# Start-up pacing of loads, first-layer operand preparation and warm-up, and a multi-engine final normalisation and store

A Trainium2 kernel in Tile, reviewed for correctness before it was run.

## The reference

~~~python
import jax, jax.numpy as jnp
from jax import lax
import numpy as np
D_MODEL = 2048
BATCH = 1
SEQ = 256
DEPTH = 2
HEAD_DIM = 128
N_RET_HEADS = 6
N_ATT_HEADS = 6
N_GMLP_GROUPS = 4
RET_WIDTH = N_RET_HEADS * HEAD_DIM
ATT_WIDTH = N_ATT_HEADS * HEAD_DIM
GMLP_WIDTH = N_GMLP_GROUPS * HEAD_DIM
MIX_WIDTH = RET_WIDTH + ATT_WIDTH + GMLP_WIDTH
IN_SPLITS = (RET_WIDTH, RET_WIDTH, RET_WIDTH, RET_WIDTH,
             ATT_WIDTH, ATT_WIDTH, ATT_WIDTH,
             GMLP_WIDTH, GMLP_WIDTH)
IN_WIDTH = sum(IN_SPLITS)
RET_CHUNK = 128
ATT_BLOCK = 128
GMLP_CHUNK = 128
DILATED_PATTERNS = ((128, 1), (512, 4), (2048, 16))
D_FF = 5632
CONV_WIDTH = 3
ROPE_BASE = 10000.0
EPS = 1e-6
NEG_INF = -1e30
kernel_name = "hybrid_retention_dilated_gmlp_trunk"
def rms_norm(x, w):
    xf = x.astype(jnp.float32)
    y = xf * lax.rsqrt(jnp.mean(xf * xf, axis=-1, keepdims=True) + EPS)
    return (y * w.astype(jnp.float32)).astype(x.dtype)
def layer_norm(x, w):
    xf = x.astype(jnp.float32)
    mu = jnp.mean(xf, axis=-1, keepdims=True)
    xc = xf - mu
    y = xc * lax.rsqrt(jnp.mean(xc * xc, axis=-1, keepdims=True) + EPS)
    return (y * w.astype(jnp.float32)).astype(x.dtype)
def rotary(x, pos):
    half = x.shape[-1] // 2
    inv_freq = ROPE_BASE ** (-jnp.arange(half, dtype=jnp.float32) / half)
    ang = pos.astype(jnp.float32)[:, None] * inv_freq[None, :]
    cos = jnp.cos(ang)[None, :, None, :]
    sin = jnp.sin(ang)[None, :, None, :]
    x1 = x[..., :half].astype(jnp.float32)
    x2 = x[..., half:].astype(jnp.float32)
    return jnp.concatenate([x1 * cos - x2 * sin, x1 * sin + x2 * cos], axis=-1)
def retention(q, k, v, pos):
    B, S, H, Dh = q.shape
    C = RET_CHUNK
    N = S // C
    q = rotary(q, pos)
    k = rotary(k, pos) * (Dh ** -0.5)
    v = v.astype(jnp.float32)
    log_g = jnp.log1p(-jnp.exp2(-5.0 - jnp.arange(H, dtype=jnp.float32)))
    idx = jnp.arange(C, dtype=jnp.float32)
    diff = idx[:, None] - idx[None, :]
    decay_in = jnp.where(diff[None] >= 0,
                         jnp.exp(jnp.maximum(diff, 0.0)[None] * log_g[:, None, None]), 0.0)
    xi = jnp.exp((idx[:, None] + 1.0) * log_g[None, :])
    zeta = jnp.exp((C - 1.0 - idx)[:, None] * log_g[None, :])
    chunk_decay = jnp.exp(C * log_g)
    qc = q.reshape(B, N, C, H, Dh)
    kc = k.reshape(B, N, C, H, Dh)
    vc = v.reshape(B, N, C, H, Dh)
    scores = jnp.einsum('bnqhd,bnkhd->bnhqk', qc, kc) * decay_in
    inner = jnp.einsum('bnhqk,bnkhe->bnqhe', scores, vc)
    upd = jnp.einsum('bnkhd,bnkhe->nbhde', kc * zeta[:, :, None], vc)
    def step(state, u):
        return chunk_decay[None, :, None, None] * state + u, state
    _, state_prev = lax.scan(step, jnp.zeros((B, H, Dh, Dh), jnp.float32), upd)
    cross = jnp.einsum('bnqhd,nbhde->bnqhe', qc * xi[:, :, None], state_prev)
    return (inner + cross).reshape(B, S, H, Dh)
def dilated_branch(q, k, v, window, dilation):
    B, S, H, Dh = q.shape
    blk = ATT_BLOCK
    steps = window // dilation
    span = dilation * blk
    s_pad = -(-S // span) * span
    L = s_pad // dilation
    nb = L // blk
    def to_blocks(t):
        t = jnp.pad(t.astype(jnp.float32), ((0, 0), (0, s_pad - S), (0, 0), (0, 0)))
        t = t.reshape(B, L, dilation, H, Dh).transpose(0, 3, 2, 1, 4)
        return t.reshape(B, H, dilation, nb, blk, Dh)
    def with_prev(t):
        prev = jnp.pad(t, ((0, 0), (0, 0), (0, 0), (1, 0), (0, 0), (0, 0)))[:, :, :, :-1]
        return jnp.concatenate([prev, t], axis=4)
    qb = to_blocks(q)
    kk = with_prev(to_blocks(k))
    vv = with_prev(to_blocks(v))
    scores = jnp.einsum('bhrnqd,bhrnkd->bhrnqk', qb, kk) * (Dh ** -0.5)
    a = jnp.arange(blk)[:, None]
    c = jnp.arange(2 * blk)[None, :]
    dist = a + blk - c
    band = (dist >= 0) & (dist <= steps)
    mask = band[None] & ((jnp.arange(nb)[:, None, None] > 0) | (c >= blk)[None])
    scores = jnp.where(mask, scores, NEG_INF)
    m = jnp.max(scores, axis=-1, keepdims=True)
    p = jnp.exp(scores - m)
    den = jnp.sum(p, axis=-1, keepdims=True)
    out = jnp.einsum('bhrnqk,bhrnkd->bhrnqd', p, vv) / den
    lse = m[..., 0] + jnp.log(den[..., 0])
    out = out.reshape(B, H, dilation, L, Dh).transpose(0, 3, 2, 1, 4).reshape(B, s_pad, H, Dh)[:, :S]
    lse = lse.reshape(B, H, dilation, L).transpose(0, 3, 2, 1).reshape(B, s_pad, H)[:, :S]
    return out, lse
def dilated_attention(q, k, v):
    outs, lses = [], []
    for window, dilation in DILATED_PATTERNS:
        o, l = dilated_branch(q, k, v, window, dilation)
        outs.append(o)
        lses.append(l)
    wts = jax.nn.softmax(jnp.stack(lses, axis=0), axis=0)
    return jnp.einsum('pbsh,pbshd->bshd', wts, jnp.stack(outs, axis=0))
def chunk_gmlp(u, v, ln_w, ws, bs):
    B, S, _ = u.shape
    C = GMLP_CHUNK
    G = N_GMLP_GROUPS
    N = S // C
    u = jax.nn.gelu(u)
    v = layer_norm(jax.nn.gelu(v), ln_w)
    tri = jnp.tril(jnp.ones((C, C), dtype=bool))
    wm = jnp.where(tri[None], ws, jnp.zeros_like(ws))
    vc = v.reshape(B, N, C, G, HEAD_DIM)
    sp = jnp.einsum('gqk,bnkgc->bnqgc', wm, vc) + bs.T[None, None, :, :, None]
    return u * sp.reshape(B, S, GMLP_WIDTH)
def conv_ffn(x, w_up, conv_w, conv_b, w_down):
    S = x.shape[1]
    h = x @ w_up
    hp = jnp.pad(h, ((0, 0), (CONV_WIDTH - 1, 0), (0, 0)))
    acc = conv_b + conv_w[0] * hp[:, 0:S]
    for j in range(1, CONV_WIDTH):
        acc = acc + conv_w[j] * hp[:, j:j + S]
    gate, val = jnp.split(acc, 2, axis=-1)
    return (jax.nn.silu(gate) * val) @ w_down
def hybrid_layer(x, pos, norm1_w, w_in, ret_norm_w, att_norm_w, gmlp_ln_w, gmlp_ws, gmlp_bs,
                 gmlp_out_w, w_out, norm2_w, w_up, conv_w, conv_b, w_down):
    B, S, _ = x.shape
    h = rms_norm(x, norm1_w)
    proj = h @ w_in
    offsets = [int(o) for o in np.cumsum(IN_SPLITS)[:-1]]
    rq, rk, rv, rg, aq, ak, av, gu, gv = jnp.split(proj, offsets, axis=-1)
    def heads(t):
        return t.reshape(B, S, -1, HEAD_DIM)
    ret = retention(heads(rq), heads(rk), heads(rv), pos)
    ret = rms_norm(ret, ret_norm_w.reshape(N_RET_HEADS, HEAD_DIM)).reshape(B, S, RET_WIDTH)
    ret = jax.nn.silu(rg.astype(jnp.float32)) * ret
    att = dilated_attention(heads(aq), heads(ak), heads(av)).reshape(B, S, ATT_WIDTH)
    att = rms_norm(att, att_norm_w)
    gm = rms_norm(chunk_gmlp(gu, gv, gmlp_ln_w, gmlp_ws, gmlp_bs), gmlp_out_w)
    mixed = jnp.concatenate([ret.astype(x.dtype), att.astype(x.dtype), gm.astype(x.dtype)], axis=-1)
    x = x + mixed @ w_out
    x = x + conv_ffn(rms_norm(x, norm2_w), w_up, conv_w, conv_b, w_down)
    return x
def setup_inputs(seed: int = 0) -> dict:
    key = jax.random.key(seed)
    ks = jax.random.split(key, 16)
    f32 = jnp.float32
    def gain(k, shape):
        return 1.0 + 0.02 * jax.random.normal(k, shape, f32)
    return {
        "x": jax.random.normal(ks[0], (BATCH, SEQ, D_MODEL), f32),
        "norm1_w": gain(ks[1], (DEPTH, D_MODEL)),
        "w_in": jax.random.normal(ks[2], (DEPTH, D_MODEL, IN_WIDTH), f32) * D_MODEL ** -0.5,
        "ret_norm_w": gain(ks[3], (DEPTH, RET_WIDTH)),
        "att_norm_w": gain(ks[4], (DEPTH, ATT_WIDTH)),
        "gmlp_ln_w": gain(ks[5], (DEPTH, GMLP_WIDTH)),
        "gmlp_ws": jax.random.normal(ks[6], (DEPTH, N_GMLP_GROUPS, GMLP_CHUNK, GMLP_CHUNK), f32) * GMLP_CHUNK ** -0.5,
        "gmlp_bs": 1.0 + 0.01 * jax.random.normal(ks[7], (DEPTH, N_GMLP_GROUPS, GMLP_CHUNK), f32),
        "gmlp_out_w": gain(ks[8], (DEPTH, GMLP_WIDTH)),
        "w_out": jax.random.normal(ks[9], (DEPTH, MIX_WIDTH, D_MODEL), f32) * MIX_WIDTH ** -0.5,
        "norm2_w": gain(ks[10], (DEPTH, D_MODEL)),
        "w_up": jax.random.normal(ks[11], (DEPTH, D_MODEL, 2 * D_FF), f32) * D_MODEL ** -0.5,
        "conv_w": jax.random.normal(ks[12], (DEPTH, CONV_WIDTH, 2 * D_FF), f32) * CONV_WIDTH ** -0.5,
        "conv_b": 0.01 * jax.random.normal(ks[13], (DEPTH, 2 * D_FF), f32),
        "w_down": jax.random.normal(ks[14], (DEPTH, D_FF, D_MODEL), f32) * D_FF ** -0.5,
        "final_norm_w": gain(ks[15], (D_MODEL,)),
    }
def reference(x, norm1_w, w_in, ret_norm_w, att_norm_w, gmlp_ln_w, gmlp_ws, gmlp_bs, gmlp_out_w,
              w_out, norm2_w, w_up, conv_w, conv_b, w_down, final_norm_w):
    pos = jnp.arange(x.shape[1], dtype=jnp.int32)
    for l in range(DEPTH):
        x = hybrid_layer(x, pos, norm1_w[l], w_in[l], ret_norm_w[l], att_norm_w[l], gmlp_ln_w[l],
                         gmlp_ws[l], gmlp_bs[l], gmlp_out_w[l], w_out[l], norm2_w[l], w_up[l],
                         conv_w[l], conv_b[l], w_down[l])
    return rms_norm(x, final_norm_w)
_first_inputs = setup_inputs
def setup_inputs(seed=0):
    import zlib
    import numpy as np
    out = dict(_first_inputs(seed))
    spreads = {}
    factors = {'ret_norm_w': 7.318,
     'att_norm_w': 3.836,
     'gmlp_ln_w': 8.0,
     'gmlp_bs': 8.0,
     'gmlp_out_w': 5.147,
     'norm2_w': 3.376,
     'conv_b': 6.532,
     'final_norm_w': 2.751}
    for name, (base, spread) in spreads.items():
        noise = np.random.default_rng([zlib.crc32(name.encode()), seed]).standard_normal(out[name].shape)
        drawn = base * np.exp(spread * noise) if base else spread * noise
        out[name] = __import__('jax').numpy.asarray(drawn.astype(out[name].dtype))
    for name, factor in factors.items():
        out[name] = (out[name] * factor).astype(out[name].dtype)
    return out
_narrow_inputs = setup_inputs
def setup_inputs(seed=0):
    out = dict(_narrow_inputs(seed))
    wider = {'ret_norm_w': 3.18,
     'att_norm_w': 3.28,
     'gmlp_ln_w': 5.16,
     'gmlp_bs': 8.18,
     'gmlp_out_w': 3.25,
     'final_norm_w': 3.09}
    for name, times in wider.items():
        mean = out[name].mean()
        out[name] = (mean + times * (out[name] - mean)).astype(out[name].dtype)
    return out
_drawn_inputs = setup_inputs
def setup_inputs(seed=0):
    import zlib
    import numpy as np
    out = dict(_drawn_inputs(seed))
    spreads = {}
    factors = {}
    for name, (base, spread) in spreads.items():
        noise = np.random.default_rng([zlib.crc32(name.encode()), seed]).standard_normal(out[name].shape)
        drawn = base * np.exp(spread * noise) if base else spread * noise
        out[name] = __import__('jax').numpy.asarray(drawn.astype(out[name].dtype))
    for name, factor in factors.items():
        out[name] = (out[name] * factor).astype(out[name].dtype)
    return out
~~~

## The kernel before

This version passed the check below.

~~~python
from collections import deque
import concourse.bass as bass
import concourse.tile as tile
from concourse import mybir
from concourse.masks import make_identity
import concourse._compat as _compat
def _warn_once_fixed(msg, *args, **kwargs):
    kwargs.pop("level", None)
_compat.warn_once_per_call_stack = _warn_once_fixed
_compat.log.warn_once_per_call_stack = _warn_once_fixed
try:
    bass.log.warn_once_per_call_stack = _warn_once_fixed
except Exception:
    pass
F32 = mybir.dt.float32
F32R = mybir.dt.float32r
AF = mybir.ActivationFunctionType
ALU = mybir.AluOpType
AX = mybir.AxisListType
P = 128
D = 2048
S = 256
DEPTH = 2
H = 6
G = 4
DFF = 5632
NK = D // P
INW = 6400
UPW = 2 * DFF
NF = DFF // P
EPS = 1e-6
SCALE = P ** -0.5
RQ, RK, RV, RG, AQ, AK, AV, GU, GV = 0, 768, 1536, 2304, 3072, 3840, 4608, 5376, 5888
PIECE = 1024
PPC = 1
RAW = 5
CHUNK = PIECE * PPC
TOTAL = DEPTH * (D * INW + D * D + D * UPW + DFF * D) // P
NCHUNK = TOTAL // CHUNK
SLACK = 64
PLACES = ((32, 0), (0, 32))
LAYER_PIECES = TOTAL // PIECE // DEPTH
QK_PIECES = 2 * H * D // PIECE
AV_PIECES = H * D // PIECE
REST_PIECES = (2 * H + 2 * G) * D // PIECE
APART = 4
WARM = 7
FFN_PARTS = ((0, 16), (16, 32), (32, 44))
C_N1 = 0
C_N2 = C_N1 + DEPTH * NK
C_MIX = C_N2 + DEPTH * NK
C_FN = C_MIX + DEPTH * NK
C_BS = C_FN + NK
C_CONV = C_BS + DEPTH * G
NPAR = C_CONV + DEPTH * 88 * 4
K_LC = 0
K_RM = K_LC + 384
K_COS = K_RM + H * 256
K_SIN = K_COS + 256
NCST = K_SIN + 256
MIX_ROWS = [768 + i * P for i in range(6)] + [1536 + i * P for i in range(4)] + [i * P for i in range(6)]
Q_ATT, Q_GM, Q_RET = 0, 6, 10
def token_major(p):
    p %= LAYER_PIECES
    a, b = QK_PIECES + AV_PIECES, 2 * QK_PIECES + AV_PIECES
    return QK_PIECES <= p < a or b <= p < b + REST_PIECES
class Weights:
    def __init__(self, nc, stream, raw, hp, lp, ahead, step):
        self.nc, self.stream, self.raw, self.hp, self.lp = nc, stream, raw, hp, lp
        self.ahead, self.step = ahead, step
        self.plan = []
        self.pos = 0
        self.loaded = {}
        self.nload = 0
        self.parts = {}
        self.nsplit = 0
        self.npieces = TOTAL // PIECE
        self.stirred = False
        self.moved = 0
    def place(self, p):
        other = self.stirred and p - self.moved >= APART
        if other:
            self.stirred, self.moved = False, p
        a = PLACES[token_major(p)][other]
        return slice(a, a + PIECE)
    def load(self, upto):
        while self.nload < min(upto, NCHUNK):
            c = self.nload
            t = self.raw.tile([P, CHUNK], F32, name=f"raw{c}", tag="raw")
            self.nc.sync.dma_start(t, self.stream[c])
            self.loaded[c] = t
            self.nload += 1
    def first(self, c, *between):
        t = self.raw.tile([P, CHUNK], F32, name=f"raw{c}", tag="raw")
        for i, load in enumerate(between):
            load()
            sl = slice(i * CHUNK // 2, (i + 1) * CHUNK // 2)
            self.nc.sync.dma_start(t[:, sl], self.stream[c][:, sl])
        self.loaded[c] = t
        self.nload += 1
    def split_hi(self, p, halves=(0, 1)):
        c = p // PPC
        self.load(c + 1)
        src = self.loaded[c][:, (p % PPC) * PIECE : (p % PPC + 1) * PIECE]
        if p not in self.parts:
            at = self.place(p)
            hi = self.hp.tile([P, PIECE + SLACK], F32R, name=f"hi{p}", tag="hi")
            lo = self.lp.tile([P, PIECE + SLACK], F32R, name=f"lo{p}", tag="lo")
            self.parts[p] = (hi[:, at], lo[:, at], src)
        hi = self.parts[p][0]
        for h in self._halves(p, halves):
            self.nc.scalar.activation(hi[:, h], src[:, h], AF.Copy)
    def _halves(self, p, halves):
        if len(halves) == 2 and p:
            return [slice(0, PIECE)]
        return [slice(i * PIECE // 2, (i + 1) * PIECE // 2) for i in halves]
    def split_lo(self, p, halves=(0, 1)):
        hi, lo, src = self.parts[p]
        for h in self._halves(p, halves):
            self.nc.vector.tensor_tensor(lo[:, h], src[:, h], hi[:, h].bitcast(F32), op=ALU.subtract)
        if p % PPC == PPC - 1 and 1 in halves:
            self.loaded.pop(p // PPC)
            if p >= 2:
                self.load(p // PPC + RAW + 1)
    def take(self, mat, l, row, col, width):
        p, off = divmod(self.pos, PIECE)
        if off == 0:
            new = list(range(self.nsplit, min(p + (self.ahead if p >= 8 else 2 if p else 1) + 1, self.npieces)))
            self.nsplit += len(new)
            if p < 8:
                for q in new:
                    self.split_hi(q)
                    self.split_lo(q)
                self.step(0)
                self.step(1)
            else:
                self.step(0)
                self.step(1)
                for q in new:
                    self.split_hi(q)
                    self.split_lo(q)
            self.parts.pop(p - 1, None)
        assert off + width <= PIECE
        self.plan.append((mat, l, row, col, width))
        self.pos += width
        hi, lo, _ = self.parts[p]
        return hi[:, off : off + width], lo[:, off : off + width]
def trunk_kernel(tc, x0, xt, stream, par, cst, wst, lnw, out):
    from contextlib import ExitStack
    nc = tc.nc
    V, A, T, GP = nc.vector, nc.scalar, nc.tensor, nc.gpsimd
    ctx = ExitStack()
    with ctx:
        E = ctx.enter_context
        def pool(name, bufs=1):
            return E(tc.tile_pool(name=name, bufs=bufs))
        cp, xp, pp, qp = pool("cst"), pool("xres"), pool("px"), pool("qx")
        wk, fw = pool("mix"), pool("ffn")
        raw, hp, lp = pool("raw", RAW), pool("hi", 4), pool("lo", 4)
        ps = E(tc.tile_pool(name="ps", bufs=4, space=bass.MemoryType.PSUM))
        E(tc.manual_schedule())
        ev, bg = deque(), deque()
        WIDTH = 3
        fast = [False]
        def advance(q, n):
            for g in list(q)[:n]:
                try:
                    next(g)
                except StopIteration:
                    q.remove(g)
        def step(part):
            if part == 0:
                advance(ev, len(ev))
            else:
                if fast[0]:
                    advance(ev, len(ev))
                advance(bg, WIDTH)
        def until(cond):
            n = 0
            while not cond():
                n += 1
                assert n < 100
                step(0)
                step(1)
        def run(g):
            ev.append(g)
        W = Weights(nc, stream, raw, hp, lp, 3, step)
        live = [0]
        def matmul(*args, **kw):
            W.stirred = True
            T.matmul(*args, **kw)
        def transpose(*args):
            W.stirred = True
            T.transpose(*args)
        def mm():
            until(lambda: live[0] < 4)
            live[0] += 1
            return ps.tile([P, 512], F32, name="mm", tag="mm")
        def mt():
            return mm()[:, 0:S]
        def mx():
            return ps.tile([P, 512], F32, name="mx", tag="mx")
        ones = cp.tile([P, P], F32, name="ones")
        GP.memset(ones, 1.0)
        prm = cp.tile([P, NPAR], F32, name="prm")
        warm = cp.tile([P, 2], F32, name="warm")
        GP.memset(warm, 0.0)
        A.activation(warm, warm, AF.Copy)
        first = xp.tile([P, NK + 4 * S], F32, name="xg0", tag="xg0")
        XG = [first[:, NK:]] + [xp.tile([P, 4 * S], F32, name=f"xg{i}", tag=f"xg{i}") for i in range(1, 4)]
        X = [XG[j // 4][:, (j % 4) * S : (j % 4 + 1) * S] for j in range(NK)]
        h = NK + 2 * S
        W.first(0, lambda: nc.sync.dma_start(first[:, 0:h], x0[:, 0:h]), lambda: nc.sync.dma_start(first[:, h:], x0[:, h:]))
        W.load(2)
        nc.sync.dma_start(XG[1], xt[1])
        W.load(4)
        nc.sync.dma_start(XG[2], xt[2])
        nc.sync.dma_start(XG[3], xt[3])
        cs = cp.tile([P, NCST], F32, name="cs")
        ident = cp.tile([P, P], F32, name="ident")
        make_identity(nc, ident)
        mhalf = cp.tile([P, 12], F32, name="mhalf")
        GP.memset(mhalf, -0.5)
        hs_bufs = [cp.tile([P, S + 2], F32, name=f"hs{i}") for i in range(4)]
        for t in hs_bufs:
            GP.memset(t[:, 0:2], 0.0)
        LC = cs[:, K_LC : K_LC + 384]
        COS = cs[:, K_COS : K_COS + 256]
        SIN = cs[:, K_SIN : K_SIN + 256]
        t = mx()
        for _ in range(WARM):
            T.matmul(t[:, 0:P], ones, ones, start=True, stop=True)
        PX = [None] * NK
        QX = [None] * NK
        norm = {"n": 0}
        def pow_mhalf(dst, src, n, k):
            V.tensor_scalar(src, src, 1.0 / k, EPS, op0=ALU.mult, op1=ALU.add)
            GP.tensor_tensor(dst, src, mhalf[:, :n], op=ALU.pow)
        def split_hi(dst, src, w):
            A.activation(dst[:, 0:S], src, AF.Copy, scale=w)
        def split_lo(dst, src, w):
            V.scalar_tensor_tensor(dst[:, S : 2 * S], src, w, dst[:, 0:S].bitcast(F32),
                                   op0=ALU.mult, op1=ALU.subtract)
        def operand(j, wcol):
            w = first[:, j : j + 1] if wcol == C_N1 else prm[:, wcol + j : wcol + j + 1]
            p = pp.tile([P, 2 * S], F32R, name=f"p{j}", tag=f"p{j}")
            split_hi(p, X[j], w)
            yield
            split_lo(p, X[j], w)
            PX[j] = p
        def squares(j):
            if j == 0:
                norm["acc"] = cp.tile([P, S], F32, name="sqacc", tag="sqacc")
                norm["n"] = 0
                A.activation(norm["acc"], X[j], AF.Square)
            else:
                sq = temp()
                A.activation(sq, X[j], AF.Square)
                yield
                if j == NK - 1:
                    norm["end"] = sq
                else:
                    V.tensor_tensor(norm["acc"], norm["acc"], sq, op=ALU.add)
            norm["n"] += 1
        def weighted(m):
            A.activation(X[m], X[m], AF.Copy, scale=prm[:, C_FN + m : C_FN + m + 1])
            yield
        def both(*gens):
            gens = list(gens)
            while gens:
                for g in list(gens):
                    try:
                        next(g)
                    except StopIteration:
                        gens.remove(g)
                if gens:
                    yield
        def finish_norm(rot, final=False):
            while norm["n"] < NK:
                yield
            for _ in range(0 if final else 4 if W.pos < 10 * PIECE else 2):
                yield
            t = mx()
            for j in range(2):
                for i, part in enumerate((norm["acc"], norm["end"])):
                    matmul(t[:, j : j + 1], part[:, j * P : (j + 1) * P], ones[:, 0:1], start=i == 0, stop=i == 1)
            ms = cp.tile([P, 2], F32, name="ms", tag="ms")
            rcol = cp.tile([P, 2], F32, name="rcol", tag="rcol")
            V.tensor_scalar(ms, t[:, 0:2], 1.0 / D, EPS, op0=ALU.mult, op1=ALU.add)
            GP.tensor_tensor(rcol, ms, mhalf[:, 0:2], op=ALU.pow)
            diag = cp.tile([P, S], F32, name="diag", tag="diag")
            for j in range(2):
                V.tensor_scalar(diag[:, j * P : (j + 1) * P], ident, rcol[:, j : j + 1], None, op0=ALU.mult)
            yield
            t = mx()
            matmul(t[:, 0:S], ones, diag, start=True, stop=True)
            if final:
                rbc = t[:, 0:S]
            else:
                rbc = cp.tile([P, S], F32, name="rbc", tag="rbc")
                A.activation(rbc, t[:, 0:S], AF.Copy)
            norm["col"], norm["bc"] = rcol, rbc
            norm["ready"] = True
            if rot:
                for _ in range(12):
                    yield
                c = wk.tile([P, S], F32, name="cosr", tag="cosr")
                s = wk.tile([P, S], F32, name="sinr", tag="sinr")
                V.tensor_tensor(c, COS, rbc, op=ALU.mult)
                V.tensor_tensor(s, SIN, rbc, op=ALU.mult)
                norm["cos"], norm["sin"] = c, s
        def proj_t(mat, l, rows, cols, opnd, evac, lead):
            n = len(rows)
            groups = [list(range(lead))] + [[m] for m in range(lead, len(cols))]
            for g in groups:
                fast[0] = lead > 0 and W.pos > 0 and (len(g) > 1 or g[0] == len(cols) - 1)
                acc = {m: mt() for m in g}
                ends = [n] if len(g) == 1 else [4, 8, n] if W.pos == 0 else [8, n]
                for k0, k1 in zip([0] + ends, ends):
                    for m in g:
                        for k in range(k0, k1):
                            x = opnd(k)
                            hi, lo = W.take(mat, l, rows[k], cols[m], P)
                            xh, xl = x[:, 0:S], x[:, S : 2 * S]
                            terms = ((hi, xh), (hi, xl), (lo, xh)) if l == 0 else ((hi, xh), (lo, xh), (hi, xl))
                            for i, (w, v) in enumerate(terms):
                                T.matmul(acc[m], w, v, start=k == 0 and i == 0, stop=k == n - 1 and i == 2)
                        if k == n - 1:
                            run(evac(m, acc[m]))
        def moved(acc):
            t = temp()
            A.activation(t, acc, AF.Copy)
            live[0] -= 1
            return t
        def scaled(acc, out):
            if norm["ready"]:
                V.tensor_tensor(out, acc, norm["bc"], op=ALU.mult)
                live[0] -= 1
            else:
                t = moved(acc)
                yield
                yield from normed()
                V.tensor_tensor(out, t, norm["bc"], op=ALU.mult)
        def normed():
            while not norm["ready"]:
                yield
        def temp():
            return fw.tile([P, S], F32, name="t", tag="t", bufs=4)
        def proj_n(mat, l, col, width, evac):
            acc = [mm(), mm()]
            for k in range(NK):
                x = PX[k]
                hi, lo = W.take(mat, l, k * P, col, width)
                halves = [slice(c, c + S) for c in range(0, width, S)]
                for j in range(2):
                    xh, xl = x[:, j * P : (j + 1) * P], x[:, S + j * P : S + (j + 1) * P]
                    for i, (v, w) in enumerate(((xh, hi), (xh, lo), (xl, hi))):
                        for c in halves:
                            T.matmul(acc[j][:, c], v, w[:, c], start=k == 0 and i == 0 and c.start == 0,
                                     stop=k == NK - 1 and i == 2, skip_group_check=True)
            for j in range(2):
                evac(j, acc[j][:, 0:width])
                live[0] -= 1
        def p_of(k):
            until(lambda: PX[k] is not None)
            return PX[k]
        def q_of(k):
            until(lambda: QX[k] is not None)
            return QX[k]
        def mixed_block(slot, l, src, c0):
            t = mx()
            for j in range(2):
                transpose(t[:, j * P : (j + 1) * P], src[j][:, c0 : c0 + P], ident)
            q = qp.tile([P, 2 * S], F32R, name=f"q{slot}", tag=f"q{slot}")
            w = prm[:, C_MIX + l * NK + slot : C_MIX + l * NK + slot + 1]
            yield
            split_hi(q, t[:, 0:S], w)
            split_lo(q, t[:, 0:S], w)
            QX[slot] = q
        def attention(h, qk, av, done):
            for _ in range(h if h < WIDTH else 0):
                yield
            t = mx()
            q, k = qk[h][:, 0:S], qk[h][:, S : 2 * S]
            matmul(t[:, 0:P], q[:, 0:P], k[:, 0:P], start=True, stop=True)
            matmul(t[:, P : 3 * P], q[:, P : 2 * P], k, start=True, stop=True)
            yield
            s = wk.tile([P, 384], F32, name="s", tag="s", bufs=3)
            V.scalar_tensor_tensor(s, t[:, 0:384], SCALE, LC, op0=ALU.mult, op1=ALU.add)
            nm = wk.tile([P, 2], F32, name="nm", tag="nm", bufs=3)
            V.tensor_reduce(nm[:, 0:1], s[:, 0:P], axis=AX.X, op=ALU.max, negate=True)
            V.tensor_reduce(nm[:, 1:2], s[:, P:384], axis=AX.X, op=ALU.max, negate=True)
            yield
            den = wk.tile([P, 2], F32, name="den", tag="den", bufs=3)
            A.activation(s[:, 0:P], s[:, 0:P], AF.Exp, bias=nm[:, 0:1], accum_out=den[:, 0:1])
            A.activation(s[:, P:384], s[:, P:384], AF.Exp, bias=nm[:, 1:2], accum_out=den[:, 1:2])
            yield
            V.reciprocal(den, den)
            t = mx()
            for i in range(3):
                transpose(t[:, i * P : (i + 1) * P], s[:, i * P : (i + 1) * P], ident)
            yield
            pt = wk.tile([P, 384], F32, name="pt", tag="pt", bufs=3)
            A.activation(pt, t[:, 0:384], AF.Copy)
            yield
            c = slice(h * P, (h + 1) * P)
            t = mx()
            matmul(t[:, 0:P], pt[:, 0:P], av[0][:, c], start=True, stop=True)
            matmul(t[:, P : 2 * P], pt[:, P : 2 * P], av[0][:, c], start=True, stop=False)
            matmul(t[:, P : 2 * P], pt[:, 2 * P : 384], av[1][:, c], start=False, stop=True)
            yield
            for j in range(2):
                A.activation(av[j][:, c], t[:, j * P : (j + 1) * P], AF.Copy, scale=den[:, j : j + 1])
            done.append(h)
        def attention_out(l, av, done):
            while len(done) < H:
                yield
            yield from row_norm(av, 768)
            for h in range(H):
                bg.append(mixed_block(Q_ATT + h, l, av, h * P))
        def row_norm(src, n):
            ss = wk.tile([P, 2], F32, name="ss", tag="ss", bufs=2)
            for j in range(2):
                junk = wk.tile([P, 768], F32, name="junk", tag="junk")
                A.activation(junk[:, 0:n], src[j][:, 0:n], AF.Square, accum_out=ss[:, j : j + 1])
            yield
            r = wk.tile([P, 2], F32, name="rr", tag="rr", bufs=2)
            pow_mhalf(r, ss, 2, n)
            yield
            for j in range(2):
                V.tensor_scalar(src[j][:, 0:n], src[j][:, 0:n], r[:, j : j + 1], None, op0=ALU.mult)
            yield
        def retention(h, qk, rv, scale):
            t = mx()
            q, k = qk[h][:, 0:S], qk[h][:, S : 2 * S]
            matmul(t[:, 0:S], k[:, 0:P], q, start=True, stop=True)
            matmul(t[:, S : S + P], k[:, P : 2 * P], q[:, P : 2 * P], start=True, stop=True)
            yield
            m = cs[:, K_RM + h * S : K_RM + (h + 1) * S]
            s = wk.tile([P, 384], F32, name="rs", tag="pt", bufs=3)
            V.tensor_tensor(s[:, 0:S], t[:, 0:S], m, op=ALU.mult)
            V.tensor_tensor(s[:, S : S + P], t[:, S : S + P], m[:, 0:P], op=ALU.mult)
            yield
            c = slice(h * P, (h + 1) * P)
            t = mx()
            matmul(t[:, 0:P], s[:, 0:P], rv[0][:, c], start=True, stop=True)
            matmul(t[:, P : 2 * P], s[:, P : 2 * P], rv[0][:, c], start=True, stop=False)
            matmul(t[:, P : 2 * P], s[:, 2 * P : 384], rv[1][:, c], start=False, stop=True)
            yield
            for j in range(2):
                V.tensor_copy(rv[j][:, c], t[:, j * P : (j + 1) * P])
            yield
            ss = wk.tile([P, 2], F32, name="rss", tag="rss", bufs=3)
            for j in range(2):
                junk = wk.tile([P, 768], F32, name="junk", tag="junk")
                A.activation(junk[:, 0:P], rv[j][:, c], AF.Square, accum_out=ss[:, j : j + 1])
            yield
            r = wk.tile([P, 2], F32, name=f"rr{h}", tag=f"rr{h}")
            pow_mhalf(r, ss, 2, P)
            yield
            scale[h] = r
        def ret_out(l, rv, rg, scale, h):
            while h not in scale:
                yield
            r = scale[h]
            c = slice(h * P, (h + 1) * P)
            for j in range(2):
                V.scalar_tensor_tensor(rv[j][:, c], rv[j][:, c], r[:, j : j + 1], rg[j][:, c],
                                       op0=ALU.mult, op1=ALU.mult)
            yield
            yield from mixed_block(Q_RET + h, l, rv, h * P)
        def gmlp_v(gv, vsum, lw, done):
            V.tensor_scalar(vsum, vsum, -1.0 / 512, None, op0=ALU.mult)
            for j in range(2):
                V.tensor_scalar(gv[j], gv[j], vsum[:, j : j + 1], None, op0=ALU.add)
            yield
            vs = wk.tile([P, 2], F32, name="vs", tag="vs")
            for j in range(2):
                junk = wk.tile([P, 768], F32, name="junk", tag="junk")
                A.activation(junk[:, 0:512], gv[j], AF.Square, accum_out=vs[:, j : j + 1])
            yield
            r = wk.tile([P, 2], F32, name="vr", tag="vr")
            pow_mhalf(r, vs, 2, 512)
            yield
            for j in range(2):
                V.scalar_tensor_tensor(gv[j], gv[j], r[:, j : j + 1], lw, op0=ALU.mult, op1=ALU.mult)
            yield
            done.append(0)
        def gmlp(l, gu, gv, ws, done):
            while not done:
                yield
            yield
            for j in range(2):
                t = mx()
                for g in range(G):
                    c = slice(g * P, (g + 1) * P)
                    matmul(t[:, c], ws[:, c], gv[j][:, c], start=True, stop=True)
                yield
                for g in range(G):
                    c = slice(g * P, (g + 1) * P)
                    b = C_BS + l * G + g
                    V.scalar_tensor_tensor(gu[j][:, c], t[:, c], prm[:, b : b + 1], gu[j][:, c],
                                           op0=ALU.add, op1=ALU.mult)
            yield from row_norm(gu, 512)
            for g in reversed(range(G)):
                bg.appendleft(mixed_block(Q_GM + g, l, gu, g * P))
        def first_operands(i, a=0, b=4):
            for j in range(4 * i + a, 4 * i + b):
                yield from operand(j, C_N1)
        def all_of(g):
            for _ in g:
                pass
        def later_operands():
            def sq(i):
                gens = [squares(j) for j in range(4 * i, 4 * i + 4)]
                for g in gens:
                    next(g, None)
                for g in gens:
                    all_of(g)
            all_of(first_operands(1))
            yield
            sq(0)
            for i in (2, 3):
                all_of(first_operands(i))
            for i in (1, 2, 3):
                yield
                sq(i)
        def layer_params(l):
            ws = wk.tile([P, 512], F32, name="ws", tag="ws")
            lw = wk.tile([P, 512], F32, name="lw", tag="lw")
            norm["ws"], norm["lw"] = ws, lw
            for _ in range(8 if l == 0 else 1):
                yield
            if l == 0:
                nc.sync.dma_start(cs, cst)
                yield
                yield
                nc.sync.dma_start(prm, par)
                yield
                yield
            nc.sync.dma_start(ws, wst[l])
            nc.sync.dma_start(lw, lnw[l])
            GP.affine_select(ws, ws, pattern=[[0, G], [1, P]], compare_op=ALU.is_ge, fill=0.0, base=0,
                             channel_multiplier=-1)
        for i in range(2):
            all_of(first_operands(0, 2 * i, 2 * i + 2))
            W.split_hi(0, (i,))
            W.split_lo(0, (i,))
        W.nsplit = 1
        run(later_operands())
        for l in range(DEPTH):
            run(layer_params(l))
            norm["ready"] = False
            bg.append(finish_norm(True))
            allrows = [k * P for k in range(NK)]
            QX[:] = [None] * NK
            aqk, rqk = [None] * H, [None] * H
            def att_qk(m, acc):
                h, half = m // 2, m % 2
                if half == 0:
                    aqk[h] = qp.tile([P, 2 * S], F32, name=f"aqk{h}", tag=f"q{Q_ATT + h}")
                yield from scaled(acc, aqk[h][:, half * S : (half + 1) * S])
            proj_t("w_in", l, allrows, [c + h * P for h in range(H) for c in (AQ, AK)], p_of, att_qk, 4)
            fast[0] = False
            def col_evac(dst, c0, w, func, sums=None):
                def ev_n(j, acc):
                    until(lambda: norm["ready"])
                    kw = {} if sums is None else dict(accum_out=sums[:, j : j + 1])
                    A.activation(dst[j][:, c0 : c0 + w], acc, func, scale=norm["col"][:, j : j + 1], **kw)
                return ev_n
            def pair(name, w):
                return [wk.tile([P, w], F32, name=f"{name}{j}", tag=f"{name}{j}") for j in range(2)]
            av = pair("av", 768)
            for c0, w in ((0, 512), (512, 256)):
                proj_n("w_in", l, AV + c0, w, col_evac(av, c0, w, AF.Copy))
            adone = []
            for h in range(H):
                bg.append(attention(h, aqk, av, adone))
            bg.append(attention_out(l, av, adone))
            def ret_qk(m, acc):
                h, half = m // 2, m % 2
                if half == 0:
                    rqk[h] = qp.tile([P, 2 * S], F32, name=f"rqk{h}", tag=f"q{Q_RET + h}")
                o = rqk[h][:, half * S : (half + 1) * S]
                t = moved(acc)
                yield
                sw = wk.tile([P, S], F32, name="sw", tag="sw", bufs=2)
                A.activation(sw[0:64, :], t[64:128, :], AF.Copy)
                A.activation(sw[64:128, :], t[0:64, :], AF.Copy)
                V.tensor_tensor(o, t, norm["cos"], op=ALU.mult)
                yield
                V.tensor_tensor(sw, sw, norm["sin"], op=ALU.mult)
                V.tensor_tensor(o, o, sw, op=ALU.add)
            proj_t("w_in", l, allrows, [c + h * P for h in range(H) for c in (RQ, RK)], p_of, ret_qk, 0)
            rv = pair("rv", 768)
            for c0, w in ((0, 512), (512, 256)):
                proj_n("w_in", l, RV + c0, w, col_evac(rv, c0, w, AF.Copy))
            rscale = {}
            for h in range(H):
                bg.append(retention(h, rqk, rv, rscale))
            gv, gu = pair("gv", 512), pair("gu", 512)
            vsum = wk.tile([P, 2], F32, name="vsum", tag="vsum")
            proj_n("w_in", l, GV, 512, col_evac(gv, 0, 512, AF.Gelu_apprx_tanh, vsum))
            vdone = []
            bg.appendleft(gmlp_v(gv, vsum, norm["lw"], vdone))
            proj_n("w_in", l, GU, 512, col_evac(gu, 0, 512, AF.Gelu_apprx_tanh))
            bg.appendleft(gmlp(l, gu, gv, norm["ws"], vdone))
            rg = pair("rg", 768)
            for c0, w, heads in ((0, 512, range(0, 4)), (512, 256, range(4, 6))):
                proj_n("w_in", l, RG + c0, w, col_evac(rg, c0, w, AF.Silu))
                for h in heads:
                    bg.append(ret_out(l, rv, rg, rscale, h))
            def ev_out(wcol):
                def ev_x(m, acc):
                    V.tensor_tensor(X[m], X[m], acc, op=ALU.add)
                    live[0] -= 1
                    if wcol is not None:
                        yield
                        yield from both(squares(m), operand(m, wcol) if wcol >= 0 else weighted(m))
                return ev_x
            PX[:] = [None] * NK
            proj_t("w_out", l, MIX_ROWS, [m * P for m in range(NK)], q_of, ev_out(C_N2 + l * NK), 4)
            norm["ready"] = False
            bg.append(finish_norm(False))
            conv = C_CONV + l * 352
            def conv_col(ch, i):
                return prm[:, conv + ch * 4 + i : conv + ch * 4 + i + 1]
            hsn, an = [0], [0]
            A_TAGS = ("gu0", "gu1", "gv0", "gv1")
            def up_evac(f0):
                gate = {}
                def ev_up(m, acc):
                    f, val = f0 + m // 2, m % 2
                    ch = f + NF * val
                    hs = hs_bufs[hsn[0] % len(hs_bufs)]
                    hsn[0] += 1
                    yield from scaled(acc, hs[:, 2 : S + 2])
                    yield
                    a = wk.tile([P, 512], F32, name="a", tag=A_TAGS[an[0] % 4])[:, 0:S]
                    an[0] += 1
                    A.activation(a, hs[:, 2 : S + 2], AF.Identity, scale=conv_col(ch, 2), bias=conv_col(ch, 3))
                    yield
                    V.scalar_tensor_tensor(a, hs[:, 1 : S + 1], conv_col(ch, 1), a, op0=ALU.mult, op1=ALU.add)
                    V.scalar_tensor_tensor(a, hs[:, 0:S], conv_col(ch, 0), a, op0=ALU.mult, op1=ALU.add)
                    yield
                    if val == 0:
                        A.activation(a, a, AF.Silu)
                        gate[f] = a
                        return
                    V.tensor_tensor(a, a, gate.pop(f), op=ALU.mult)
                    yield
                    q = qp.tile([P, 2 * S], F32R, name=f"q{f - f0}", tag=f"q{f - f0}")
                    A.activation(q[:, 0:S], a, AF.Copy)
                    yield
                    V.tensor_tensor(q[:, S : 2 * S], a, q[:, 0:S].bitcast(F32), op=ALU.subtract)
                    QX[f - f0] = q
                return ev_up
            for i, (f0, f1) in enumerate(FFN_PARTS):
                last = i == len(FFN_PARTS) - 1
                QX[:] = [None] * NK
                cols = [c for f in range(f0, f1) for c in (f * P, DFF + f * P)]
                proj_t("w_up", l, allrows, cols, p_of, up_evac(f0), 4)
                wcol = None
                if last:
                    PX[:] = [None] * NK
                    wcol = C_N1 + (l + 1) * NK if l < DEPTH - 1 else -1
                proj_t("w_down", l, [f * P for f in range(f0, f1)], [m * P for m in range(NK)], q_of, ev_out(wcol), 4)
        norm["ready"] = False
        bg.append(finish_norm(False, True))
        until(lambda: norm["ready"])
        bc = norm["bc"][:, None, :].to_broadcast([P, 2, S])
        for q in range(8):
            o = XG[q // 2][:, (q % 2) * 512 : (q % 2 + 1) * 512]
            ov = o.rearrange("p (a b) -> p a b", a=2)
            V.tensor_tensor(ov, ov, bc, op=ALU.mult)
            nc.sync.dma_start(out[q], o)
        assert W.pos == TOTAL
        return W.plan
def _constants():
    import numpy as np
    c = np.zeros((P, NCST), np.float32)
    i = np.arange(P)
    d = i[:, None] - i[None, :]
    def count(d):
        n = ((d >= 0) & (d <= 128)).astype(np.int64)
        n += (d >= 0) & (d % 4 == 0)
        n += (d >= 0) & (d % 16 == 0)
        return np.where(n > 0, np.log(np.maximum(n, 1).astype(np.float64)), -1e30)
    c[:, K_LC : K_LC + 128] = count(d)
    c[:, K_LC + 128 : K_LC + 256] = count(d + 128)
    c[:, K_LC + 256 : K_LC + 384] = count(d)
    for h in range(H):
        lg = np.log1p(-(2.0 ** (-5.0 - h)))
        e = (-d).astype(np.float64)
        t = np.where(e >= 0, np.exp(np.maximum(e, 0) * lg), 0.0) * SCALE
        f = np.exp((128 + e) * lg) * SCALE
        c[:, K_RM + h * 256 : K_RM + h * 256 + 128] = t
        c[:, K_RM + h * 256 + 128 : K_RM + (h + 1) * 256] = f
    half = P // 2
    inv = (np.float32(10000.0) ** (-np.arange(half, dtype=np.float32) / np.float32(half))).astype(np.float32)
    ang = np.arange(S, dtype=np.float32)[None, :] * inv[:, None]
    co, si = np.cos(ang), np.sin(ang)
    c[:, K_COS : K_COS + S] = np.concatenate([co, co], 0)
    c[:, K_SIN : K_SIN + S] = np.concatenate([-si, si], 0)
    return c
def _pack(inputs, plan):
    import numpy as np
    a = {k: np.asarray(inputs[k]) for k in inputs}
    f32 = np.float32
    stream = np.empty((P, TOTAL), f32)
    pos = 0
    for mat, l, row, col, w in plan:
        stream[:, pos : pos + w] = a[mat][l, row : row + P, col : col + w]
        pos += w
    stream = np.ascontiguousarray(stream.reshape(P, NCHUNK, CHUNK).transpose(1, 0, 2))
    par = np.empty((P, NPAR), f32)
    def col(v):
        return v.reshape(-1, P).T
    for l in range(DEPTH):
        par[:, C_N1 + l * NK : C_N1 + (l + 1) * NK] = col(a["norm1_w"][l])
        par[:, C_N2 + l * NK : C_N2 + (l + 1) * NK] = col(a["norm2_w"][l])
        mixw = np.concatenate([a["att_norm_w"][l], a["gmlp_out_w"][l], a["ret_norm_w"][l]])
        par[:, C_MIX + l * NK : C_MIX + (l + 1) * NK] = col(mixw)
        par[:, C_BS + l * G : C_BS + (l + 1) * G] = a["gmlp_bs"][l].T
        cv = np.concatenate([a["conv_w"][l], a["conv_b"][l][None]], 0)
        par[:, C_CONV + l * 352 : C_CONV + (l + 1) * 352] = cv.reshape(4, 88, P).transpose(2, 1, 0).reshape(P, 352)
    par[:, C_FN : C_FN + NK] = col(a["final_norm_w"])
    n1 = col(a["norm1_w"][0])
    xt = np.ascontiguousarray(a["x"][0].T.reshape(4, 4, P, S).transpose(0, 2, 1, 3).reshape(4, P, 4 * S))
    wst = np.ascontiguousarray(a["gmlp_ws"].transpose(0, 3, 1, 2).reshape(DEPTH, P, 512))
    lnw = np.ascontiguousarray(np.broadcast_to(a["gmlp_ln_w"][:, None, :], (DEPTH, P, 512)))
    x0 = np.concatenate([n1, xt[0]], 1)
    return {"x0": x0, "xt": xt, "stream": stream, "par": par, "cst": _constants(), "wst": wst, "lnw": lnw}
_SHAPES = {"x0": (P, NK + 4 * S), "xt": (4, P, 4 * S), "stream": (NCHUNK, P, CHUNK), "par": (P, NPAR), "cst": (P, NCST),
           "wst": (DEPTH, P, 512), "lnw": (DEPTH, P, 512)}
def kernel(**inputs):
    import numpy as np
    import concourse.bacc as bacc
    from concourse.bass_utils import run_bass_kernel_spmd
    nc = bacc.Bacc("TRN2", target_bir_lowering=False, num_devices=1)
    args = [nc.dram_tensor(f"in_{k}_dram", s, F32, kind="ExternalInput").ap() for k, s in _SHAPES.items()]
    args.append(nc.dram_tensor("out_0_dram", (8, P, 512), F32, kind="ExternalOutput").ap())
    with tile.TileContext(nc) as tc:
        plan = trunk_kernel(tc, *args)
    arrays = {f"in_{k}_dram": v for k, v in _pack(inputs, plan).items()}
    r = run_bass_kernel_spmd(nc, [arrays], core_ids=[0])
    y = r.results[0]["out_0_dram"].reshape(8, P, 2, S).transpose(3, 0, 2, 1)
    return np.ascontiguousarray(y).reshape(1, S, D)
~~~

## The change

The change smooths both ends of the kernel. At the start it adds two warm-up matmuls, puts the fifth weight chunk ahead of the last quarter of x on the load queue, and spreads the first-layer operand splits over more steps so that ACT and DVE do not stall on x quarters still in flight. At the end, one of the eight final products moves to GpSimd, using an SBUF copy of the broadcast norm factor. The output stores then alternate between the SP and ACT queues.

~~~diff
--- before.py
+++ after.py
@@ -43,9 +43,9 @@
 QK_PIECES = 2 * H * D // PIECE
 AV_PIECES = H * D // PIECE
 REST_PIECES = (2 * H + 2 * G) * D // PIECE
 APART = 4
-WARM = 7
+WARM = 9
 FFN_PARTS = ((0, 16), (16, 32), (32, 44))
 C_N1 = 0
 C_N2 = C_N1 + DEPTH * NK
 C_MIX = C_N2 + DEPTH * NK
@@ -214,8 +214,9 @@
         W.load(2)
         nc.sync.dma_start(XG[1], xt[1])
         W.load(4)
         nc.sync.dma_start(XG[2], xt[2])
+        W.load(5)
         nc.sync.dma_start(XG[3], xt[3])
         cs = cp.tile([P, NCST], F32, name="cs")
         ident = cp.tile([P, P], F32, name="ident")
         make_identity(nc, ident)
@@ -519,10 +520,13 @@
                     all_of(g)
             all_of(first_operands(1))
             yield
             sq(0)
-            for i in (2, 3):
-                all_of(first_operands(i))
+            yield
+            yield
+            all_of(first_operands(2))
+            yield
+            all_of(first_operands(3))
             for i in (1, 2, 3):
                 yield
                 sq(i)
         def layer_params(l):
@@ -667,14 +671,24 @@
                 proj_t("w_down", l, [f * P for f in range(f0, f1)], [m * P for m in range(NK)], q_of, ev_out(wcol), 4)
         norm["ready"] = False
         bg.append(finish_norm(False, True))
         until(lambda: norm["ready"])
-        bc = norm["bc"][:, None, :].to_broadcast([P, 2, S])
-        for q in range(8):
+        def product(eng, q, by):
             o = XG[q // 2][:, (q % 2) * 512 : (q % 2 + 1) * 512]
             ov = o.rearrange("p (a b) -> p a b", a=2)
-            V.tensor_tensor(ov, ov, bc, op=ALU.mult)
-            nc.sync.dma_start(out[q], o)
+            eng.tensor_tensor(ov, ov, by[:, None, :].to_broadcast([P, 2, S]), op=ALU.mult)
+            return o
+        for q in range(8):
+            if q == 6:
+                continue
+            o = product(V, q, norm["bc"])
+            if q == 0:
+                bc2 = cp.tile([P, S], F32, name="rbc", tag="rbc")
+                A.activation(bc2, norm["bc"], AF.Copy)
+                o2 = product(GP, 6, bc2)
+            (nc.scalar if q % 2 else nc.sync).dma_start(out[q], o)
+            if q == 3:
+                nc.sync.dma_start(out[6], o2)
         assert W.pos == TOTAL
         return W.plan
 def _constants():
     import numpy as np
~~~

## The check

The check is the build for the chip, then a run in the instruction-level simulator with its race detector on. The run must end, and the outputs must be finite and agree with the reference within bounds. The ways it can end:

A. it passes
B. a data race: two accesses to the same memory (SBUF, PSUM or DRAM) that nothing orders, a PSUM bank conflict among them
C. a semaphore race: a wait that different increments can meet, or an increment or clear that is not ordered with a wait and can change what the wait sees
D. deadlock or hang: instructions wait on each other for ever, whether the build finds the cycle, the simulator stops, or the run times out
E. NaN or inf turns up in an output or on the way
F. wrong values: finite, but they differ from the reference by more than the check allows
G. a read of memory that was never written or still holds another tile's data, or an access out of bounds
H. the build refuses the kernel: no space, an operand or instruction that the hardware rules do not allow, or a check of the builder such as low-precision accumulation
I. the chip stops the program with an error

## The review, before the run

**Loads.** `raw` has `RAW = 5` slots. `W.load(5)` brings chunks 0..4 and fills them without reuse. Chunk 5 is requested in `split_lo(2)`, after the reads of chunk 0. Safe.

**Warm-up.** Nine matmuls write one `mx` tile that nothing reads. Safe.

**Tail.**
- `norm["bc"]` is a PSUM tile, so GpSimd gets `bc2`, an SBUF copy. This respects the rule of the Trainium skill's "PSUM — Partial Sum Buffer" that GpSimd cannot touch PSUM.
- ACT's copy and DVE's products read the same bank in one tracked tile, which Tile serialises.
- Products 6 and 7 use disjoint columns of `XG[3]`.
- `o2` is set at q == 0 and stored at q == 3, and all eight outputs are stored once.
- Tag `rbc` is free by then.

**Operand readiness.** `p_of(k)` steps until `PX[k]` exists. With the new yields, operands 4..7 appear at the step of piece 0, 8..11 at piece 3 and 12..15 at piece 4. Each arrives before its first use, so no extra steps occur.

**The `t` tag (`bufs=4`)** deserves the least trust. `squares` and `moved` share it, and moved projections keep their slot until `norm["ready"]`.

The first group has four accumulators and ends on pieces 4, 5, 6 and 7. `att_qk` for m = 0..3 therefore runs `moved` at the steps of pieces 5, 6, 7 and 8. Call these temporaries A0..A3.

Before the change:
- `sq(3)` ran at piece 4.
- `finish_norm` yields four times (`4 if W.pos < 10 * PIECE`), at pieces 4..7. It emits the matmuls that read `norm["end"]` at piece 8.
- At that point `end`, A0, A1 and A2 fill the four slots, and A3 waits for `end`.
- The releasing matmul follows only piece 7's matmuls on PE. Piece 7 was split long before, so A3 gets its slot.
- `ready` is set at piece 9, before att4 runs at piece 10. The old count is five temporaries over four slots, just resolvable.

After the change:
- `later_operands` reaches `sq(1)`, `sq(2)` and `sq(3)` at pieces 5, 6 and 7.
- `sq(2)` and `sq(3)` have three and two free slots. They can still drain, because DVE adds release earlier squares.
- After piece 7, `end`, A0, A1 and A2 hold all four slots.
- `finish_norm` yields at pieces 7, 8, 9 and 10. It emits the `end` matmul at piece 11 and sets `ready` at piece 12.

At piece 8, `take` calls `self.step(0)` first, so A3's copy enters the ACT stream. Pieces 10 and 11 are split afterwards, since `nsplit` was 10 after piece 7. Under `tc.manual_schedule()`, taken here to keep each engine in written order, this closes a cycle:
- A3's copy on ACT needs the slot of `end`.
- `end` is released by PE matmuls emitted at piece 11, behind piece 10's matmuls.
- Piece 10's matmuls need `hi10`.
- `split_hi(10)` is on ACT, behind A3's copy.

A second cycle is independent of PE. At piece 10 att4 also calls `moved`, because `ready` is still false. A4 needs the slot of A0, A1 or A2. Those are freed by DVE products with `rbc`, and `A.activation(rbc, ...)` is emitted on ACT at piece 12, behind A4. Att5 at piece 12's `step(0)` adds a sixth held temporary.

`live` does not protect against this. `moved` decrements it when the PSUM tile is copied, while the SBUF temporary stays held.

**Doubt.** If the scheduler may move ready ACT work past a copy blocked on its slot, both cycles open and the kernel passes. The old version proves only that other engines may run on while ACT waits. The hand-built stepping suggests per-engine program order.

**Numerics.** The sum order of the squares is unchanged and the final product is the same fp32 multiply.

Chances: A 11%, B 1%, C 1%, D 82%, E 0.5%, F 1%, G 1%, H 2%, I 0.5%.
Forecast: D

## The result

The version deadlocked.

~~~text
DeadlockException: Deadlock detected!
Tile t_503 (needed by I-504, InstActivation from kernel.py::333) is waiting for a slot of tag 't' (without tag= or offset=, a tile's tag is its name) of pool 'ffn' (bufs=4); all of that tag's slots are held by t_387, t_431, t_469, t_475.
Tile raw15_509 (needed by I-510, InstDMACopy from kernel.py::90) is waiting for a slot of tag 'raw' of pool 'raw' (bufs=5); all of that tag's slots are held by raw10_288, raw11_330, raw12_372, raw13_417, raw14_461.
If the tiles on a line above must be live at the same time, raise bufs= for their tag or give some of them another tag.
  line 757, in kernel: with tile.TileContext(nc) as tc:
~~~

## The repair

A later version passed the same check. Against the failing version:

~~~diff
--- before.py
+++ after.py
@@ -125,7 +125,7 @@
     def take(self, mat, l, row, col, width):
         p, off = divmod(self.pos, PIECE)
         if off == 0:
-            new = list(range(self.nsplit, min(p + (self.ahead if p >= 8 else 2 if p else 1) + 1, self.npieces)))
+            new = list(range(self.nsplit, min(p + (self.ahead if p else 1) + 1, self.npieces)))
             self.nsplit += len(new)
             if p < 8:
                 for q in new:
@@ -213,9 +213,8 @@
         W.first(0, lambda: nc.sync.dma_start(first[:, 0:h], x0[:, 0:h]), lambda: nc.sync.dma_start(first[:, h:], x0[:, h:]))
         W.load(2)
         nc.sync.dma_start(XG[1], xt[1])
-        W.load(4)
+        W.load(5)
         nc.sync.dma_start(XG[2], xt[2])
-        W.load(5)
         nc.sync.dma_start(XG[3], xt[3])
         cs = cp.tile([P, NCST], F32, name="cs")
         ident = cp.tile([P, P], F32, name="ident")
@@ -521,11 +520,8 @@
             all_of(first_operands(1))
             yield
             sq(0)
-            yield
-            yield
-            all_of(first_operands(2))
-            yield
-            all_of(first_operands(3))
+            for i in (2, 3):
+                all_of(first_operands(i))
             for i in (1, 2, 3):
                 yield
                 sq(i)
~~~

## Which parts matter

Each of these was run through the same check:

- only the part of the repair at lines 128 to 128 (from `new = list(range(self.nsplit, min(p + (self.ahead if p >= 8 else 2 if `) of the failing version: deadlocked, as before
- only the part of the repair at lines 216 to 218 (from `W.load(4)`) of the failing version: deadlocked, as before
- only the part of the repair at lines 524 to 528 (from `yield`) of the failing version: passed the check

## Why

The fault is in `later_operands`. The two bare `yield` lines after `sq(0)` and the one between `all_of(first_operands(2))` and `all_of(first_operands(3))` move the last squares from the step of piece 4 to that of piece 7. `finish_norm` waits for them, so the norm also comes three pieces later, while the projection's evacuations keep their places.

Squares and `moved` share `tag="t", bufs=4`. The first group of four accumulators ends on pieces 4, 5, 6 and 7, so `moved` runs for m = 0, 1, 2, 3 at the steps of pieces 5, 6, 7 and 8.

The tile and instruction numbers can be counted out, since both come from one counter:
- Piece 5: after `raw12_372` and its DMA come four squares, four adds and `aqk0`. The copy for m = 0 then gets `t_387`.
- Piece 6: after `raw13_417` come four squares and four adds. The copy for m = 1 gets `t_431`.
- Piece 7: after `raw14_461` come four squares, the last being `t_469`, which is `norm["end"]`. Three adds and `aqk1` follow, and the copy for m = 2 gets `t_475`.
- Then come 24 matmuls of piece 7 (477 to 500), one `mm` tile, the `cs` load, and `t_503` with I-504. This is the copy for m = 3, at piece 8.

The next numbers are `hi10`, `lo10`, the activation and the subtraction of piece 10, then `raw15_509` and I-510.

Waiter and holders in code order: the four holders are all written before I-504. The instructions that would free them come after it.
- `t_469` is freed by the `norm["end"]` matmuls. `finish_norm` now yields at pieces 7, 8, 9 and 10 and emits them at piece 11. On PE they stand behind piece 10's matmuls, which need `hi10`. The activation that writes `hi10` is on ACT, behind I-504.
- `t_387`, `t_431` and `t_475` are freed by products with `rbc`. The ACT copy that writes `rbc` is emitted at piece 12, also behind I-504.

The `raw15` line is a consequence. It needs the slot of `raw10`, whose readers are the split of piece 10, stuck behind I-504. `raw` is not short of buffers.

In the earlier version `finish_norm` emitted the `norm["end"]` matmuls at piece 8's `step(1)`, before the split of piece 10 and behind PE work already split. It set `ready` at piece 9. The copy for m = 3 still waited for a slot, but that wait could end, and m = 4 did not call `moved`.

**The repair.** Lines 524 to 528, which restore the old loop, passed alone. They cure the fault, because the `norm["end"]` matmuls come before the split of piece 10 again, and the `rbc` copy before the step at which m = 4 is evacuated. The margin stays thin: four slots with a fifth claimant that must wait for one.

Line 128 alone deadlocked. It splits piece 10 at piece 7, so by count the `norm["end"]` slot can be freed. But m = 4 then calls `moved` at piece 10 with `ready` still false. A0 to A3 hold every slot, and `rbc` is behind that copy. This is consistent with the second cycle, though that run's message is not printed.

Lines 216 to 218 alone deadlocked; they only reorder loads. `WARM = 9` and the new tail stay in the version that passed, so they do not cause it by themselves, and no instruction of the cycle comes from them.

By count, six `t` buffers would also hold A0 to A4 and `norm["end"]`, with m = 5 taking the last one's slot. That is not run, and the SBUF room is not shown.

The message lists slot waits and holders, not the program-order edges. That ACT keeps written order here is inferred from `tc.manual_schedule()` and from `hi10` not being listed as waiting for a slot.

## On a chip

The build stopped, so no program reached a chip. Engine streams in this order would be expected to hang there: the "TensorE: Matmul & The Clock Gate" page of the Trainium skill calls ScalarE's queue strict FIFO, and its "Debugging Trainium Hangs" page names an unsatisfiable set of waits as a usual cause of kernel hangs. This is an inference from those pages and the code's order, not a run.

## The review in hindsight

The review was right in letter and in mechanism. The deciding step was placing each producer and release on the piece grid: "`finish_norm` yields at pieces 7, 8, 9 and 10. It emits the `end` matmul at piece 11 and sets `ready` at piece 12", set against the copy for m = 3 at piece 8 and the split of piece 10 after it. The tool's holders are exactly the four it listed: `end`, A0, A1 and A2.

Its second cycle, through `rbc` and the copy for m = 4, would account for why line 128 alone did not help. That run splits piece 10 early and still deadlocked.

It also saw that `live` does not count the SBUF temporaries, and that the old version was "just resolvable". Its one open doubt, whether ready ACT work may pass a copy that waits for a slot, is answered by the failure as far as the message shows.

It did not foresee the `raw15` line. That line follows from the same blocked split and changes nothing in the argument.

## What to carry to other kernels

When a change delays a step in a hand-paced schedule, list every tile held until that step and count its tag's slots at the new trip. Then find the instruction that frees each slot in the written order of its own engine, and check that for at least one slot neither it nor anything before it there depends on work queued behind the waiter. A tag that already has one claimant too many may be resolvable only because of the present order, as the restored lines 524 to 528 showed here. When the tool lists several waiting tiles, find the one the others follow from before raising `bufs=`.
